# A change to a kernel

A Trainium2 kernel in Tile. Each change is traced through the code before it is run; then its result is given, and at the end why.

## The inputs

From the reference program:

~~~python
D_MODEL = 1024
BATCH = 1
SEQ = 512
DEPTH = 2
HEAD_DIM = 64
NSA_HEADS = 8
NSA_KV_GROUPS = 1
NSA_HPG = NSA_HEADS // NSA_KV_GROUPS
SB_HEADS = 4
SB_HEAD_DIM = 128
ROPE_THETA = 500000.0
ROT_DIM = HEAD_DIM // 4
CMP_BLOCK = 32
CMP_STRIDE = 16
CMP_HIDDEN = 256
SEL_BLOCK = 64
SEL_TOP_N = 8
WINDOW = 512
Q_BLOCK = 128
D_FF = 4 * D_MODEL
RMS_EPS = 1e-6
NSA_W = NSA_HEADS * HEAD_DIM
KV_W = NSA_KV_GROUPS * HEAD_DIM
SB_W = SB_HEADS * SB_HEAD_DIM
IN_W = NSA_W + 6 * KV_W + 3 * NSA_HEADS + 3 * SB_W + 2 * D_MODEL
kernel_name = 'hybrid_nsa_stickbreaking_sqrelu_block'
_drawn_inputs = setup_inputs
def setup_inputs(seed: int = 0) -> dict:
    key = jax.random.key(seed)
    ks = jax.random.split(key, 12)
    f32 = jnp.float32
    def nrm(k, shape, fan_in):
        return jax.random.normal(k, shape, f32) * (fan_in ** -0.5)
    x = jax.random.normal(ks[0], (BATCH, SEQ, D_MODEL), f32)
    positions = jnp.broadcast_to(jnp.arange(SEQ, dtype=jnp.int32)[None, :], (BATCH, SEQ))
    norm_g = 1.0 + 0.05 * jax.random.normal(ks[1], (DEPTH, 4, D_MODEL), f32)
    w_in = nrm(ks[2], (DEPTH, D_MODEL, IN_W), D_MODEL)
    cmp_pe = 0.5 * jax.random.normal(ks[3], (DEPTH, 2, CMP_BLOCK, HEAD_DIM), f32)
    cmp_w1 = nrm(ks[4], (DEPTH, 2, CMP_BLOCK * HEAD_DIM, CMP_HIDDEN), CMP_BLOCK * HEAD_DIM)
    cmp_w2 = nrm(ks[5], (DEPTH, 2, CMP_HIDDEN, HEAD_DIM), CMP_HIDDEN)
    w_nsa_o = nrm(ks[6], (DEPTH, NSA_W, D_MODEL), NSA_W)
    w_sb_o = nrm(ks[7], (DEPTH, SB_W, D_MODEL), SB_W)
    w_out = nrm(ks[8], (DEPTH, D_MODEL, D_MODEL), D_MODEL)
    w_ff1 = nrm(ks[9], (DEPTH, D_MODEL, D_FF), D_MODEL)
    w_ff2 = nrm(ks[10], (DEPTH, D_FF, D_MODEL), D_FF)
    return {'x': x, 'positions': positions, 'norm_g': norm_g, 'w_in': w_in, 'cmp_pe': cmp_pe,
            'cmp_w1': cmp_w1, 'cmp_w2': cmp_w2, 'w_nsa_o': w_nsa_o, 'w_sb_o': w_sb_o,
            'w_out': w_out, 'w_ff1': w_ff1, 'w_ff2': w_ff2}
def setup_inputs(seed=0):
    import zlib
    import numpy as np
    out = dict(_drawn_inputs(seed))
    spreads = {}
    factors = {}
    for name, (base, spread) in spreads.items():
        noise = np.random.default_rng([zlib.crc32(name.encode()), seed]).standard_normal(out[name].shape)
        drawn = base * np.exp(spread * noise) if base else spread * noise
        out[name] = __import__('jax').numpy.asarray(drawn.astype(out[name].dtype))
    for name, factor in factors.items():
        out[name] = (out[name] * factor).astype(out[name].dtype)
    return out
~~~

## The kernel

This version passes the check below. Parts that the changes do not touch are left out, as marked.

~~~python
import numpy as np
from contextlib import ExitStack
import concourse.bass as bass
import concourse.tile as tile
from concourse import mybir
from concourse._compat import with_exitstack
F32 = mybir.dt.float32
F32R = mybir.dt.float32r
I32 = mybir.dt.int32
AF = mybir.ActivationFunctionType
# ... lines 11 to 17 stand in the diff
KT = D // P
DEPTH = 2
EPS = 1e-6
NEG = -1e30
QT = T // P
NC = 31
SHUF = list(range(8, 16)) + list(range(0, 8)) + list(range(16, 32))
C_MASK, C_IDENT, C_CM, C_COL, C_W = 0, 640, 768, 896, 904
# ... lines 26 to 33 left out
def layer_kernel(ctx, tc, xT, pos, gvec, tri, consts, smalls, w_in, w1, w_o, w_out, ff1, ff2, out):
    nc = tc.nc
    V, S, G, E = nc.vector, nc.scalar, nc.gpsimd, nc.tensor
    cp = ctx.enter_context(tc.tile_pool(name="cp", bufs=1))
    sp = ctx.enter_context(tc.tile_pool(name="sp", bufs=1))
    pp = ctx.enter_context(tc.tile_pool(name="pp", bufs=2, space=PSUM))
    dp = ctx.enter_context(tc.tile_pool(name="dp", bufs=1, space=bass.MemoryType.DRAM))
    xsave = dp.tile([P, KT, T], F32, name="xsave")
    BUFS = {"L": 20, "Q": 12, "P": 12, "pt": 4, "t": 4, "f": 4, "sig": 4, "act": 16, "st": 1, "sq": 1, "R": 2}
    def big(tag, name, dt=F32):
        return sp.tile([P, T], dt, tag=tag, bufs=BUFS[tag], name=name)
    def half(name):
        return sp.tile([P, 256], F32, tag="sv", bufs=3, name=name)
    def psum(tag, name):
        return pp.tile([P, T], F32, tag=tag, bufs=2, name=name)
    bank = [0]
    def any_bank(name):
        bank[0] += 1
        return psum(("d", "s", "t", "o")[bank[0] % 4], name)
# ... lines 53 to 58 left out
    mask = cst[:, C_MASK:C_MASK + 640]
    zero = cst[:, C_MASK:C_MASK + 512]
    ident = cst[:, C_IDENT:C_IDENT + P]
    cmask = cst[:, C_CM:C_CM + P].rearrange("p (q c) -> p q c", c=32)
    col = lambda i: cst[:, C_COL + i:C_COL + i + 1]
    invf, sgn, rowvis, one_c = col(0), col(1), col(2), col(3)
# ... lines 65 to 68 left out
    trin = cp.tile([P, P], F32R, name="trin")
    onen = cp.tile([P, P], F32R, name="onen")
    rc = cp.tile([P, P], F32R, name="rc")
# ... lines 72 to 76 left out
        S.activation(trin, tr, AF.Copy, scale=-1.0)
        S.activation(onen, ones, AF.Copy, scale=-1.0)
        S.activation(rc, ones, AF.Copy, scale=0.0)
# ... lines 80 to 92 left out
        S.activation(n, ang, AF.Sin, scale=0.5)
        S.activation(s4, ang, AF.Sin, scale=0.25)
# ... lines 95 to 105 left out
    def gsub(out, a, b):
        G.tensor_tensor(out, a, b, ALU.subtract)
    class Weight:
        def __init__(self, src, tag="w", sub=None):
            raw = sp.tile([P, 1024], F32, tag="wr", bufs=2, name="w_raw")
            nc.sync.dma_start(raw, src)
            if tag == "w":
                h = sp.tile([P, 1024], F32R, tag="wh", bufs=3, name="w_hi")
# ... lines 114 to 123 left out
        def hi(self, k, w=P):
            c = k * w
            return self.h[c // 512][:, c % 512:c % 512 + w]
        def lo(self, k, w=P):
            c = k * w
            return self.l[c // 512][:, c % 512:c % 512 + w]
    def split(hi, lo, src):
        S.activation(hi, src, AF.Copy)
        V.tensor_tensor(lo, src, hi.bitcast(F32), ALU.subtract)
    def three(ps, w, k, act, first, last):
        ah, al = act
        E.matmul(ps, w.hi(k), ah, start=first, stop=False)
        E.matmul(ps, w.hi(k), al, start=False, stop=False)
        return E.matmul(ps, w.lo(k), ah, start=False, stop=last)
    def dense(ps, w, acts, k0=0):
        n = len(acts)
        for k in range(n):
            three(ps, w, k0 + k, acts[k], k == 0, k == n - 1)
    HALVES = (slice(0, 256), slice(256, 512))
# ... lines 143 to 153 stand in the diff
    def rstd_fin(R, acc, c):
        n = c.stop - c.start
        ss = psum("t", "ss")[:, 0:n]
        E.matmul(ss, ones, acc, start=True, stop=True)
        v = half("var")
        y = R[:, c]
        S.activation(y, ss, AF.Ln, scale=1.0 / D, bias=eps_c)
        V.tensor_scalar(v, ss, 1.0 / D, EPS, ALU.mult, ALU.add)
        S.activation(y, y, AF.Exp, scale=-0.5)
        V.tensor_tensor(acc, y, y, ALU.mult)
        V.scalar_tensor_tensor(v, acc, -0.5, v, ALU.mult, ALU.mult)
        V.scalar_tensor_tensor(y, v, 1.5, y, ALU.add, ALU.mult)
    def xsplit(act, xk, g, c):
        h, l = act[0][:, c], act[1][:, c]
        S.activation(h, xk[:, c], AF.Copy, scale=g)
        V.scalar_tensor_tensor(l, xk[:, c], g, h.bitcast(F32), ALU.mult, ALU.subtract)
    def sq_add(acc, src, first, c, eng):
        n = c.stop - c.start
        if first:
            S.activation(acc, src, AF.Square)
        else:
            sq = big("sq", "sq")[:, 0:n]
            S.activation(sq, src, AF.Square)
# ... lines 177 to 212 stand in the diff
                G.tensor_tensor(x[k][:, c], t, xo[k], ALU.add)
                if nxt is not None:
# ... lines 215 to 226 stand in the diff
        V.stream_shuffle(sh, q, SHUF)
        G.tensor_tensor(dst, q, cosT, ALU.mult)
        V.tensor_tensor(sh, sh, sinT, ALU.mult)
        V.tensor_tensor(dst, dst, sh, ALU.add)
    def stack(q, parity, dst):
# ... lines 232 to 235 left out
    class Compress:
        def __init__(self, l, i, R, ps, sml):
# ... lines 238 to 245 left out
            src = kc[:, 0:496].rearrange("p (c k two) -> p k two c", k=8, two=2)
            src2 = kc[:, 16:512].rearrange("p (c k two) -> p k two c", k=8, two=2)
            V.tensor_tensor(blk[:, 0:8, 0:NC], src[:, :, 0, :], pe[:, 0:8, None].to_broadcast([P, 8, NC]), ALU.add)
            V.tensor_tensor(blk[:, 8:16, 0:NC], src2[:, :, 0, :], pe[:, 8:16, None].to_broadcast([P, 8, NC]), ALU.add)
            self.hl = [big("L", f"bhl{i}{j}", F32R).rearrange("p (k s c) -> p k s c", s=2, c=32) for j in range(2)]
            for j in range(2):
# ... lines 252 to 286 stand in the diff
                for j in range(2):
                    E.matmul(po[0:64, 0:32], w2(j), ht[:, 32 * j:32 * j + 32], start=(j == 0), stop=(j == 1))
                S.activation(rc[0:64, 0:32], po[0:64, 0:32], AF.Copy)
                V.tensor_tensor(rc[0:64, 32:64], po[0:64, 0:32], rc[0:64, 0:32].bitcast(F32), ALU.subtract)
                S.activation(rc[64:128, 64:128], rc[0:64, 0:64].bitcast(F32), AF.Copy)
                return rc
            for j in range(2):
                E.matmul(po[0:32, 0:64], ht[:, 32 * j:32 * j + 32], w2(j), start=(j == 0), stop=(j == 1))
            vc = cp.tile([32, P], F32R, tag="vc", bufs=1, name="vc")
# ... lines 296 to 314 stand in the diff
        if l == 0:
            constants(*tab)
# ... lines 317 to 340 stand in the diff
        V.tensor_tensor(gts[0:24], gts[0:24], R[0:24], ALU.mult)
        gate = cp.tile([P, 96], F32, tag="gate", name="gate")
        K1 = [big("L", "K1s", F32R), big("L", "K1w", F32R)]
        K2 = [big("L", "K2s", F32R), big("L", "K2w", F32R)]
        def keys():
# ... lines 346 to 353 left out
        V2 = [big("L", f"V2{b}", F32R).rearrange("p (k s d) -> p k s d", s=2, d=64) for b in range(2)]
        def values():
            pt = psum("t", "v_t")
# ... lines 357 to 359 left out
            for b in range(2):
                S.activation(V2[b][:, :, 0, :], pv[:, :, b, :], AF.Copy)
                V.tensor_tensor(V2[b][:, :, 1, :], pv[:, :, b, :], V2[b][:, :, 0, :].bitcast(F32), ALU.subtract)
            pt = psum("t", "g_t")
            for qt in range(QT):
                E.transpose(pt[:, 24 * qt:24 * qt + 24], gts[0:24, P * qt:P * qt + P], ident[0:24, 0:24])
            S.activation(gate, pt[:, 0:96], AF.Exp, scale=-1.0)
# ... lines 367 to 374 stand in the diff
            rope(qr, q, "f", tab)
            for j in range(2):
                xr = big("L", f"xr{a}{j}", F32R)
                stack(qr, j, xr)
                Xs.append(xr)
            ph, pl = big("P", "qph", F32R), big("P", "qpl", F32R)
            split(ph, pl, q)
            plain.append((ph, pl))
        def scores(a, Sc):
            pc = psum("s", "sc")
            for qt in range(QT):
                for i in range(2):
# ... lines 387 to 411 stand in the diff
            V.tensor_reduce(cm, Sc, AX.X, ALU.max)
            V.tensor_tensor(Sc, Sc, cm[:, :, :, None].to_broadcast(b4), ALU.subtract)
            S.activation(Sc, Sc, AF.Exp, scale=0.125)
            cs = cp.tile([P, QT, 4], F32, tag="cs8", bufs=2, name="cs8")
            V.tensor_reduce(cs, Sc, AX.X, ALU.add)
            V.reciprocal(cs, cs)
# ... lines 418 to 572 stand in the diff
            wo = Weight(w_o[l, m])
            pa = psum("o", "ya")
            dense(pa, wo, o_nsa)
            V.tensor_tensor(sig[0], pa, sig[0], ALU.mult)
            pb = psum("o", "yb")
            dense(pb, wo, o_sb, k0=4)
            V.tensor_tensor(sig[1], pb, sig[1], ALU.mult)
            V.tensor_tensor(sig[0], sig[0], sig[1], ALU.add)
            tg = "Q" if m < 6 else "L"
# ... lines 582 to 589 stand in the diff
            ps = any_bank("wout")
# ... lines 591 to 597 stand in the diff
            hs = []
            def relu2(m, ps):
                r = big("t", "relu")
                V.scalar_tensor_tensor(r, ps, 0.0, R, ALU.max, ALU.mult)
                S.activation(r, r, AF.Square)
                tg = "Q" if m < 6 else "L"
# ... lines 604 to 620 stand in the diff
            for m in range(KT if c < 3 else 5):
                ps = any_bank("ff2")
                dense(ps, Weight(ff2[l, c, m]), hs)
                if c == 0:
                    V.tensor_copy(ffa[m], ps)
                else:
# ... lines 627 to 644 stand in the diff
    c[:, C_MASK + 512:C_MASK + 640] = np.where(p[None, :] <= p[:, None], 0.0, NEG)
    c[:, C_IDENT:C_IDENT + P] = np.eye(P)
    t = np.arange(T).reshape(QT, P)
    cl = 16 * np.arange(32) + 31
    cm = np.where(cl[None, None, :] <= t[:, :, None], 0.0, NEG)
# ... lines 650 to 661 left out
def _layout(x, positions, norm_g, w_in, cmp_pe, cmp_w1, cmp_w2, w_nsa_o, w_sb_o, w_out, w_ff1, w_ff2):
    L = DEPTH
    xT = x[0].T.reshape(KT, P, T).transpose(1, 0, 2)
# ... lines 665 to 667 left out
    ng = w_in[:, :, 896:920].reshape(L, KT, P, 24).transpose(0, 2, 1, 3).reshape(L, P, 192)
    smalls = np.concatenate([pe, w2, ng], axis=2)
    kv = lambda i: np.arange(512 + 64 * i, 576 + 64 * i)
    cols = [np.concatenate([kv(0), kv(1)]), np.concatenate([kv(2), kv(4)]), np.concatenate([kv(3), kv(5)])]
# ... lines 672 to 679 left out
    w1 = cmp_w1.reshape(L, 2, 4, 4, P, 256).transpose(0, 1, 2, 4, 3, 5)
# ... lines 681 to 688 left out
def kernel(**inputs):
# ... lines 690 to 694 left out
    for name, a in host.items():
        arrays[f"in_{name}_dram"] = a
        args.append(nc.dram_tensor(f"in_{name}_dram", a.shape, mybir.dt.from_np(a.dtype), kind="ExternalInput").ap())
    args.append(nc.dram_tensor("out_0_dram", (P, KT, T), F32, kind="ExternalOutput").ap())
# ... lines 699 to 703 left out
~~~

## The check

Each version is built for the chip and then run in the instruction-level simulator with its race detector on. The run must end, and the outputs must be finite and agree with the reference within bounds. A version can fail by a data race, a semaphore race, a deadlock, NaN or inf, wrong values, a read of memory that it has not written, or a refusal by the build. The simulator fills memory that was never written with NaN and refuses most reads of bytes that still belong to an earlier tile. Tile gives a tile its slot at its first write; tiles of one tag take their slots in the order in which the code first writes them, while other ready work may be reordered; a deadlock over slots is found when the kernel is built. The race detector takes semaphore waits and drains, with what follows from them, as order. Queue order serves between TensorE's matmuls and transposes, except in the row-tile case below; on another engine it does not order a compute instruction's write after an earlier compute instruction's read, whatever the distance. It also counts as data races, when nothing orders them, two engines on one PSUM bank and 32-partition quadrant, reads included; two matmuls from different row tiles of one tiling mode into one bank and quadrant; and two Pool instructions in which different Q7 cores both read or both write the same 16 partitions, the cores being counted from each operand's start partition. A wait on an engine's compute instruction covers its earlier compute instructions. Most reads of SBUF or PSUM bytes last written under another tensor's name are refused, padding included.

## Change 1, to the kernel above

~~~diff
--- before.py
+++ after.py
@@ -11,7 +11,9 @@
 ALU = mybir.AluOpType
 AX = mybir.AxisListType
 PSUM = bass.MemoryType.PSUM
-PRIO = 2000
+LEAD = 2
+FILL_NSA = 4
+FILL_SB = (3, 3)
 P = 128
 T = 512
 D = 1024
@@ -143,11 +145,10 @@
     FULL = (slice(0, 512),)
     def cols(acts, c):
         return [(h[:, c], l[:, c]) for h, l in acts]
-    def dense_head(group, acts, halves):
-        for c in halves:
-            for k in range(KT):
-                for ps, w in group:
-                    three(ps[:, c], w, k, (acts[k][0][:, c], acts[k][1][:, c]), k == 0, k == KT - 1)
+    def head_step(group, acts, c, ks):
+        for k in ks:
+            for ps, w in group:
+                three(ps[:, c], w, k, (acts[k][0][:, c], acts[k][1][:, c]), k == 0, k == KT - 1)
     def gcol(l, n, k):
         c = (l * 4 + n) * KT + k
         return gv[:, c:c + 1]
@@ -177,36 +178,35 @@
             eng.tensor_tensor(acc, acc, sq, ALU.add)
     def new_acts():
         return [(big("act", f"ah{k}", F32R), big("act", f"al{k}", F32R)) for k in range(KT)]
-    def tail(l, n, mixed, acc, psrc, group, acts, prev, src, nxt):
+    def tail(l, n, mixed, acc, load, acts, prev, src, nxt, head):
+        group = (5, 6, 7)
         na = new_acts() if nxt is not None else None
-        ws = {}
-        pst = {}
         R = big("R", "Rpost")
         R2 = big("R", "Rpre") if nxt is not None else None
-        for hf, c in enumerate(HALVES):
-            xo = []
-            if src is not None:
-                for j in range(4):
-                    t = big("sig", "x_old").rearrange("p (a t) -> p a t", a=2)
-                    nc.sync.dma_start(t, src[:, 2 * j:2 * j + 2, c])
-                    xo += [t[:, 0, :], t[:, 1, :]]
-                if hf == 0:
-                    for k in range(KT):
-                        x[k] = big("L", f"x{k}")
+        ws = [load(m) for m in group]
+        pst = [psum("s" if m == 7 else "o", f"tail{m}") for m in group]
+        def products(hf, i):
+            c = HALVES[hf]
+            dense(pst[i][:, c], ws[i], cols(acts, c))
+        def evacuate(hf, i):
+            c = HALVES[hf]
+            m, ps = group[i], pst[i][:, c]
+            if prev is None:
+                V.tensor_copy(mixed[m][:, c], ps)
             else:
-                xo = [x[k][:, c] for k in range(KT)]
-            for m in group:
-                if hf == 0:
-                    ws[m] = psrc(m)
-                    pst[m] = psum("o" if m != group[-1] else "s", f"tail{m}")
-                ps = pst[m][:, c]
-                dense(ps, ws[m], cols(acts, c))
-                if prev is None:
-                    V.tensor_copy(mixed[m][:, c], ps)
-                else:
-                    V.tensor_tensor(mixed[m][:, c], ps, prev[m][:, c], ALU.add)
-                sq_add(acc[:, c], mixed[m][:, c], False, c, V)
-            rstd_fin(R, acc[:, c], c)
+                V.tensor_tensor(mixed[m][:, c], ps, prev[m][:, c], ALU.add)
+            sq_add(acc[:, c], mixed[m][:, c], False, c, V)
+        def old(hf):
+            if src is None:
+                return [x[k][:, HALVES[hf]] for k in range(KT)]
+            r = []
+            for j in range(4):
+                t = big("sig", "x_old").rearrange("p (a t) -> p a t", a=2)
+                nc.sync.dma_start(t, src[:, 2 * j:2 * j + 2, HALVES[hf]])
+                r += [t[:, 0, :], t[:, 1, :]]
+            return r
+        def residual(hf, xo):
+            c = HALVES[hf]
             for k in range(KT):
                 t = big("t", "pn")[:, 0:256]
                 V.scalar_tensor_tensor(t, mixed[k][:, c], gcol(l, n, k), R[:, c], ALU.mult, ALU.mult)
@@ -215,12 +215,42 @@
                     xsplit(na[k], x[k], gcol(nxt[0], nxt[1], k), c)
                 else:
                     nc.sync.dma_start(out[:, k, c], x[k][:, c])
-            if nxt is not None:
-                acc2 = half("acc2")
-                for k in range(KT):
-                    sq_add(acc2, x[k][:, c], k == 0, c, V)
-                rstd_fin(R2, acc2, c)
-        return na, R2
+        def squares(hf):
+            c = HALVES[hf]
+            acc2 = half("acc2")
+            for k in range(KT):
+                sq_add(acc2, x[k][:, c], k == 0, c, V)
+            return acc2
+        for i in range(3):
+            products(0, i)
+            evacuate(0, i)
+        xo = old(0)
+        if src is not None:
+            for k in range(KT):
+                x[k] = big("L", f"x{k}")
+        products(1, 0)
+        rstd_fin(R, acc[:, HALVES[0]], HALVES[0])
+        evacuate(1, 0)
+        hd = head() if nxt is not None else None
+        residual(0, xo)
+        for i in (1, 2):
+            products(1, i)
+            evacuate(1, i)
+        xo = old(1)
+        if nxt is None:
+            rstd_fin(R, acc[:, HALVES[1]], HALVES[1])
+            residual(1, xo)
+            return None
+        head_step(hd, na, HALVES[0], (0, 1))
+        rstd_fin(R, acc[:, HALVES[1]], HALVES[1])
+        residual(1, xo)
+        a2 = squares(0)
+        head_step(hd, na, HALVES[0], range(2, KT))
+        head_step(hd, na, HALVES[1], (0, 1, 2))
+        rstd_fin(R2, a2, HALVES[0])
+        a2 = squares(1)
+        head_step(hd, na, HALVES[1], range(3, KT))
+        return na, R2, hd, lambda: rstd_fin(R2, a2, HALVES[1])
     def rope(dst, q, tag, tab):
         cosT, sinT = tab
         sh = big(tag, "rope_sh")
@@ -252,35 +282,36 @@
                 b = blk[:, 8 * j:8 * j + 8, :]
                 S.activation(self.hl[j][:, :, 0, :], b, AF.Copy)
                 V.tensor_tensor(self.hl[j][:, :, 1, :], b, self.hl[j][:, :, 0, :].bitcast(F32), ALU.subtract)
-            self.ph = None
-        def step(self, us):
-            if self.ph is None:
-                self.ph = psum("s", "cmp_h")[0:64, 0:256]
-            for u in us:
-                w = Weight(w1[self.l, self.i, u], sub=V if u % 2 else None)
-                for kk in range(4):
-                    k = u * 4 + kk
-                    lhs = self.hl[k // 8][:, k % 8, :, :].rearrange("p s c -> p (s c)")
-                    E.matmul(self.ph, lhs, w.hi(kk, 256), start=(k == 0), stop=False)
-                    E.matmul(self.ph, lhs, w.lo(kk, 256), start=False, stop=(k == 15))
-        def finish(self):
-            l, i, ph = self.l, self.i, self.ph
-            hs = big("t", "cmp_hs")[0:32, 0:256]
-            S.activation(hs, ph[32:64], AF.Copy)
-            V.tensor_tensor(hs, ph[0:32], hs, ALU.add)
-            u3 = big("t", "cmp_u3")[0:32, 0:256]
-            S.activation(u3, hs, AF.Square)
+            self.ph = psum("s", "cmp_h")[0:64, 0:256]
+        def load(self, u):
+            self.w = Weight(w1[self.l, self.i, u], sub=V if u % 2 else None)
+        def step(self, u):
+            for kk in range(4):
+                k = u * 4 + kk
+                lhs = self.hl[k // 8][:, k % 8, :, :].rearrange("p s c -> p (s c)")
+                E.matmul(self.ph, lhs, self.w.hi(kk, 256), start=(k == 0), stop=False)
+                E.matmul(self.ph, lhs, self.w.lo(kk, 256), start=False, stop=(k == 15))
+            if u == 3:
+                self.hs = big("t", "cmp_hs")[0:64, 0:256]
+                S.activation(self.hs, self.ph, AF.Copy)
+        def gelu(self):
+            pt = psum("t", "cmp_t")
+            for j in range(2):
+                E.transpose(pt[:, 64 * j:64 * j + 64], self.hs[:, P * j:P * j + P], ident[0:64, 0:64])
+            ht = cp.tile([P, 64], F32, tag="cmt", bufs=2, name="cmp_ht")
+            u3 = cp.tile([P, 64], F32, tag="cmu", bufs=1, name="cmp_u3")
+            V.tensor_reduce(ht.rearrange("p (j c) -> p j c", j=2), pt[:, 0:128].rearrange("p (j s c) -> p j c s", j=2, s=2),
+                            AX.X, ALU.add)
+            S.activation(u3, ht, AF.Square)
             V.tensor_scalar(u3, u3, 0.044715, 1.0, ALU.mult, ALU.add)
-            V.tensor_tensor(u3, u3, hs, ALU.mult)
+            V.tensor_tensor(u3, u3, ht, ALU.mult)
             S.activation(u3, u3, AF.Exp, scale=-2.0 * 0.7978845608028654)
             V.tensor_scalar(u3, u3, 1.0, None, ALU.add)
             V.reciprocal(u3, u3)
-            V.tensor_tensor(hs, hs, u3, ALU.mult)
-            pt = psum("t", "cmp_t")
-            for j in range(2):
-                E.transpose(pt[:, 32 * j:32 * j + 32], hs[:, P * j:P * j + P], ident[0:32, 0:32])
-            ht = cp.tile([P, 64], F32, tag="cmt", bufs=2, name="cmp_ht")
-            V.tensor_copy(ht, pt[:, 0:64])
+            V.tensor_tensor(ht, ht, u3, ALU.mult)
+            self.ht = ht
+        def finish(self):
+            i, ht = self.i, self.ht
             po = psum("t", "cmp_o")
             w2 = lambda j: self.sml[:, S_W2 + i * 128 + 64 * j:S_W2 + i * 128 + 64 * j + 64]
             if i == 0:
@@ -296,19 +327,53 @@
             S.activation(vc[:, 0:64], po[0:32, 0:64], AF.Copy)
             V.tensor_tensor(vc[:, 64:128], po[0:32, 0:64], vc[:, 0:64].bitcast(F32), ALU.subtract)
             return vc
-    def layer(l, acts, R):
-        def unit(u, tag="w"):
-            return Weight(w_in[l, u], tag)
-        def proj(u):
+    class Filler:
+        def __init__(self):
+            self.gens, self.late, self.n = [], [], 0
+        def add(self, gen):
+            self.gens.append(gen)
+        def run(self, n):
+            while n > 0 and self.gens:
+                try:
+                    next(self.gens[0])
+                    n -= 1
+                    self.n += 1
+                except StopIteration:
+                    self.gens.pop(0)
+                while self.late and self.late[0][0] <= self.n:
+                    self.late.pop(0)[1]()
+        def later(self, n, fn):
+            self.late.append((self.n + n, fn))
+        def until(self, done):
+            while not done():
+                if self.gens:
+                    self.run(1)
+                else:
+                    self.late.pop(0)[1]()
+    def head_in(l):
+        return lambda: [(psum(tg, f"head{u}"), Weight(w_in[l, u], wt))
+                        for u, (tg, wt) in enumerate((("d", "P"), ("d", "P"), ("t", "w")))]
+    def head_ff(l):
+        return lambda: [(psum(tg, f"ffh{m}"), Weight(ff1[l, m], wt))
+                        for m, (tg, wt) in enumerate((("d", "P"), ("d", "P"), ("t", "w")))]
+    def layer(l, acts, R, heads, fin):
+        fill = Filler()
+        def product(u, done):
             ps = psum("d", f"proj{u}")
-            dense(ps, unit(u), acts)
-            return ps
-        if l == 0:
-            for c in HALVES:
-                acc = half("acc0")
-                for k in range(KT):
-                    sq_add(acc, x[k][:, c], k == 0, c, V)
-                rstd_fin(R, acc, c)
+            w = Weight(w_in[l, u])
+            for k in range(KT):
+                ah, al = acts[k]
+                E.matmul(ps, w.hi(k), ah, start=(k == 0), stop=False)
+                yield
+                E.matmul(ps, w.hi(k), al, start=False, stop=False)
+                yield
+                E.matmul(ps, w.lo(k), ah, start=False, stop=(k == KT - 1))
+                if k == KT - 1:
+                    done(ps)
+                yield
+        def run(gen, n=24):
+            for _ in range(n):
+                next(gen)
         sml = big("pt", "sml")
         nc.sync.dma_start(sml[:, 0:S_W], smalls[l])
         tab = big("sig", "cosT"), big("sig", "sinT")
@@ -317,24 +382,24 @@
         else:
             for i in range(2):
                 nc.sync.dma_start(tab[i], rsave[:, i, :])
-        heads = [(psum(tg, f"head{u}"), unit(u, wt)) for u, (tg, wt) in enumerate((("d", "P"), ("d", "P"), ("o", "w")))]
-        dense_head(heads, acts, FULL if l == 0 else HALVES)
-        kk, vv = big("t", "kk"), big("t", "vv")
-        V.tensor_tensor(kk, heads[1][0], R, ALU.mult)
-        V.tensor_tensor(vv, heads[2][0], R, ALU.mult)
-        ck = Compress(l, 0, R, heads[0][0], sml)
-        cv = Compress(l, 1, R, heads[0][0], sml)
         gw = sml[:, S_NG:S_NG + 192].rearrange("p (k c) -> p k c", c=24)
         gwt = big("pt", "gw", F32R).rearrange("p (k s c) -> p k s c", s=2, c=32)
         S.activation(gwt[:, :, 0, 0:24], gw, AF.Copy)
         V.tensor_tensor(gwt[:, :, 1, 0:24], gw, gwt[:, :, 0, 0:24].bitcast(F32), ALU.subtract)
         V.tensor_scalar(gwt[:, :, :, 24:32], zero.rearrange("p (k s c) -> p k s c", s=2, c=32)[:, :, :, 24:32], 0.0, None,
                         ALU.mult)
-        pg = psum("d", "ng")
+        pg = psum("o", "ng")
         for k in range(KT):
             lhs = gwt[:, k, :, :].rearrange("p s c -> p (s c)")
             E.matmul(pg[0:64], lhs, acts[k][0], start=(k == 0), stop=False)
             E.matmul(pg[0:64], lhs, acts[k][1], start=False, stop=(k == KT - 1))
+            if k == 4:
+                fin()
+        ck = Compress(l, 0, R, heads[0][0], sml)
+        kk, vv = big("t", "kk"), big("t", "vv")
+        V.tensor_tensor(kk, heads[1][0], R, ALU.mult)
+        V.tensor_tensor(vv, heads[2][0], R, ALU.mult)
+        cv = Compress(l, 1, R, heads[0][0], sml)
         gts = big("pt", "gts")
         S.activation(gts[0:24], pg[32:56], AF.Copy)
         V.tensor_tensor(gts[0:24], pg[0:24], gts[0:24], ALU.add)
@@ -367,8 +432,8 @@
             V.tensor_scalar(gate, gate, 1.0, None, ALU.add)
             V.reciprocal(gate, gate)
         Xs, plain = [], []
-        def queries(a):
-            ps = proj(3 + a)
+        def queries(ps):
+            a = len(plain)
             q = big("f", "q")
             V.tensor_tensor(q, ps, R, ALU.mult)
             qr = big("f", "qr")
@@ -387,25 +452,38 @@
                     E.matmul(pc[:, P * qt:P * qt + P], plain[a][i][:, P * qt:P * qt + P], rc, start=(i == 0), stop=(i == 1))
             o = 2 * (a % 2)
             V.tensor_reduce(Sc[:, :, o:o + 2, :], pc.rearrange("p (q h s c) -> p q h c s", q=QT, h=2, s=2), AX.X, ALU.add)
+        q = product(3, queries)
+        run(q, 6)
         keys()
-        queries(0)
-        ck.step((0, 1))
+        for u in range(4):
+            ck.load(u)
+            run(q, 6 if u < 2 else 3)
+            ck.step(u)
         values()
-        ck.step((2, 3))
-        queries(1)
-        rc = ck.finish()
-        cv.step((0, 1))
-        queries(2)
-        cv.step((2, 3))
+        q = product(4, queries)
+        run(q, 6)
+        for u in range(4):
+            cv.load(u)
+            run(q, 4)
+            cv.step(u)
+            if u == 1:
+                ck.gelu()
+        run(q, 2)
+        ck.finish()
+        q = product(5, queries)
+        run(q, 12)
+        cv.gelu()
+        run(q, 12)
         vc = cv.finish()
-        queries(3)
-        Scs = []
-        for g in range(2):
-            Scs.append(cp.tile([P, QT, 4, 32], F32, tag="Sc", bufs=2, name="Sc"))
-            scores(2 * g, Scs[g])
-            scores(2 * g + 1, Scs[g])
+        Scs = [cp.tile([P, QT, 4, 32], F32, tag="Sc", bufs=2, name="Sc") for _ in range(2)]
+        scores(0, Scs[0])
+        q = product(6, queries)
+        run(q, 8)
+        scores(1, Scs[0])
+        run(q, 16)
         gate = gate.rearrange("p (q h b) -> p q h b", q=QT, h=8)
-        def cmp_softmax(g, Sc):
+        def cmp_softmax(g):
+            Sc = Scs[g]
             b4 = [P, QT, 4, 32]
             V.tensor_tensor(Sc, Sc, cmask[:, :, None, :].to_broadcast(b4), ALU.add)
             cm = cp.tile([P, QT, 4], F32, tag="cm8", bufs=2, name="cm8")
@@ -418,155 +496,236 @@
             V.tensor_tensor(cs, cs, gate[:, :, 4 * g:4 * g + 4, 0], ALU.mult)
             V.tensor_scalar(cs[:, 0, :], cs[:, 0, :], rowvis, None, ALU.mult)
             V.tensor_tensor(Sc, Sc, cs[:, :, :, None].to_broadcast(b4), ALU.mult)
-        def attend(g, X, Sc):
-            o = [(big("L", f"onh{p}", F32R), big("L", f"onl{p}", F32R)) for p in range(2)]
-            for qt in range(QT):
-                n = (qt + 1) * P
-                qs = slice(qt * P, qt * P + P)
-                po = psum("o", "o_nsa")
-                for b in range(2):
-                    mx = cp.tile([P, 4], F32, tag="mx", bufs=4, name="mx")
-                    sm4 = cp.tile([P, 4], F32, tag="sm4", bufs=4, name="sm4")
-                    pr = []
-                    for h in range(4):
-                        s = psum("s", "s")
-                        E.matmul(s[:, :n], X[h][:, qs], K1[b][:, :n], start=True, stop=False)
-                        E.matmul(s[:, :n], X[h][:, qs], K2[b][:, :n], start=False, stop=True)
-                        pb = big("P", "P")
-                        V.tensor_tensor_reduce(pb[:, :n], s[:, :n], mask[:, 640 - n:640], 1.0, -3e38, ALU.add, ALU.max,
-                                               accum_out=mx[:, h:h + 1])
-                        pr.append(pb)
-                    V.tensor_scalar(mx, mx, -0.125, None, ALU.mult)
-                    for h in range(4):
-                        S.activation(pr[h][:, :n], pr[h][:, :n], AF.Exp, scale=0.125, bias=mx[:, h:h + 1],
-                                     accum_out=sm4[:, h:h + 1])
-                    V.reciprocal(sm4, sm4)
-                    V.tensor_tensor(sm4, sm4, gate[:, qt, 4 * g:4 * g + 4, 1 + b], ALU.mult)
-                    for h in range(4):
-                        if qt < 9:
-                            V.tensor_scalar(pr[h][:, :n], pr[h][:, :n], sm4[:, h:h + 1], None, ALU.mult)
-                        else:
-                            G.tensor_tensor(pr[h][:, :n], pr[h][:, :n], sm4[:, h:h + 1].to_broadcast([P, n]), ALU.mult)
-                    for kt in range(qt + 1):
-                        pt = psum("t", "p_t")
-                        for h in range(4):
-                            E.transpose(pt[:, P * h:P * h + P], pr[h][:, P * kt:P * kt + P], ident)
-                        ph, pl = big("pt", "pth", F32R), big("pt", "ptl", F32R)
-                        split(ph, pl, pt)
-                        v = V2[b][:, kt, :, :].rearrange("p s d -> p (s d)")
-                        E.matmul(po, v, ph, start=(b == 0 and kt == 0), stop=False)
-                        E.matmul(po, v, pl, start=False, stop=False)
-                pt = psum("t", "pc_t")
-                for h in range(4):
-                    E.transpose(pt[0:32, P * h:P * h + P], Sc[:, qt, h, :], ident)
-                ph, pl = big("pt", "pch", F32R), big("pt", "pcl", F32R)
-                split(ph[0:32], pl[0:32], pt[0:32])
-                E.matmul(po, vc, ph[0:32], start=False, stop=False)
-                E.matmul(po, vc, pl[0:32], start=False, stop=True)
-                lo = big("t", "o_lo")
-                S.activation(lo[0:64], po[64:128], AF.Copy)
-                of = big("t", "o_f")
-                ov = of[:, 0:256].rearrange("p (a q) -> p a q", a=2)
-                pov = po.rearrange("p (a j q) -> p a j q", a=2, j=2)
-                lov = lo.rearrange("p (a j q) -> p a j q", a=2, j=2)
-                for j in range(2):
-                    V.tensor_tensor(ov[64 * j:64 * j + 64], pov[0:64, :, j, :], lov[0:64, :, j, :], ALU.add)
-                for a in range(2):
-                    split(o[a][0][:, qs], o[a][1][:, qs], ov[:, a, :])
-            return o
+        sb_in = {}
         def sb_project(h):
             qkv = []
-            for i in range(3):
-                ps = proj(7 + 3 * h + i)
+            def take(ps):
+                i = len(qkv)
                 th, tl = big("Q", f"sb{i}h", F32R), big("Q", f"sb{i}l", F32R)
                 f = big("f", "sbf")
+                qkv.append((th, tl))
                 if i == 0:
                     V.scalar_tensor_tensor(f, ps, 128.0 ** -0.5, R, ALU.mult, ALU.mult)
                 else:
                     V.tensor_tensor(f, ps, R, ALU.mult)
-                if i == 2:
+                if i < 2:
+                    S.activation(th, f, AF.Copy)
+                    gsub(tl, f, th.bitcast(F32))
+                    return
+                def turn():
                     pt = psum("d", "sbv_t")
                     for kt in range(QT):
                         E.transpose(pt[:, P * kt:P * kt + P], f[:, P * kt:P * kt + P], ident)
                     split(th, tl, pt)
-                else:
-                    S.activation(th, f, AF.Copy)
-                    gsub(tl, f, th.bitcast(F32))
-                qkv.append((th, tl))
-            return qkv
-        def sb_attend(h, qkv):
-            (qh, ql), (kh, kl), (vh, vl) = qkv
-            sps, zs = {}, {}
-            tg = "P" if h % 2 == 0 else "L"
-            shi = [big(tg, f"sph{j}", F32R) for j in range(3)]
-            slo = [big(tg, f"spl{j}", F32R) for j in range(3)]
-            loc = {0: (0, 0), 1: (1, 0), 3: (1, 384), 2: (2, 0)}
-            for kb in (3, 2, 1, 0):
-                q0 = kb * P
-                n = T - q0
-                ks = slice(q0, q0 + P)
-                z = psum("s" if kb % 2 else "t", "z")
-                zs[kb] = z
-                E.matmul(z[:, :n], kh[:, ks], qh[:, q0:], start=True, stop=False)
-                E.matmul(z[:, :n], kh[:, ks], ql[:, q0:], start=False, stop=False)
-                E.matmul(z[:, :n], kl[:, ks], qh[:, q0:], start=False, stop=True)
-                e = big("t", "sbe")
-                S.activation(e[:, :n], z[:, :n], AF.Abs)
-                S.activation(e[:, :n], e[:, :n], AF.Exp, scale=-1.0)
-                S.activation(e[:, :n], e[:, :n], AF.Ln, bias=one_c)
-                V.scalar_tensor_tensor(e[:, :n], z[:, :n], 0.0, e[:, :n], ALU.max, ALU.add)
-                G.affine_select(e[:, :P], e[:, :P], [[1, P]], ALU.is_gt, 0.0, base=0, channel_multiplier=-1)
-                j, off = loc[kb]
-                hi, lo = shi[j][:, off:off + n], slo[j][:, off:off + n]
-                split(hi, lo, e[:, :n])
-                sps[kb] = (hi, lo)
-                E.matmul(z[:, :n], trin, hi, start=False, stop=False, skip_group_check=True)
-                E.matmul(z[:, :n], trin, lo, start=False, stop=(kb == 3), skip_group_check=True)
-                for kb2 in range(kb + 1, 4):
-                    o2 = (kb2 - kb) * P
-                    for w, i in enumerate(sps[kb2]):
-                        E.matmul(z[:, o2:n], onen, i, start=False, stop=(kb2 == 3 and w == 1), skip_group_check=True)
-            po = psum("o", "o_sb")
-            for kb in (3, 2, 1, 0):
-                q0 = kb * P
-                n = T - q0
-                ks = slice(q0, q0 + P)
-                a = big("t", "sba")
-                last_exp = S.activation(a[:, :n], zs[kb][:, :n], AF.Exp)
-                G.affine_select(a[:, :P], a[:, :P], [[1, P]], ALU.is_gt, 0.0, base=0, channel_multiplier=-1)
-                ah, al = big("pt", "sah", F32R), big("pt", "sal", F32R)
-                V.tensor_copy(ah[:, :n], a[:, :n])
-                V.tensor_tensor(al[:, :n], a[:, :n], ah[:, :n].bitcast(F32), ALU.subtract)
-                E.matmul(po[:, q0:], vh[:, ks], ah[:, :n], start=(kb == 3), stop=False, skip_group_check=True)
-                E.matmul(po[:, q0:], vh[:, ks], al[:, :n], start=False, stop=False, skip_group_check=True)
-                E.matmul(po[:, q0:], vl[:, ks], ah[:, :n], start=False, stop=(kb == 0), skip_group_check=True)
-            oh, ol = big("L", f"osh{h}", F32R), big("L", f"osl{h}", F32R)
-            split(oh, ol, po)
-            return (oh, ol), last_exp
+                    sb_in[h] = qkv
+                fill.later(8, turn)
+            for i in range(3):
+                fill.add(product(7 + 3 * h + i, take))
+        sigs = {}
         def gate_project(m):
-            sig = []
-            for i in range(2):
-                ps = proj(19 + 2 * m + i)
+            s2 = []
+            def take(ps):
                 s = big("sig", "sig")
                 V.tensor_tensor(s, ps, R, ALU.mult)
-                sig.append(s)
-            return sig
-        sb_in = {0: sb_project(0), 1: sb_project(1)}
-        sigs = {0: gate_project(0), 1: gate_project(1)}
+                s2.append(s)
+                sigs[m] = s2
+            for i in range(2):
+                fill.add(product(19 + 2 * m + i, take))
+        sb_project(0)
+        sb_project(1)
+        gate_project(0)
+        groups = [(g, qt, b) for g in range(2) for qt in range(QT) for b in range(2)]
+        pend = {}
+        def nsa_scores(j, heads):
+            g, qt, b = groups[j]
+            n = (qt + 1) * P
+            qs = slice(qt * P, qt * P + P)
+            if 0 in heads:
+                mx = cp.tile([P, 4], F32, tag="mx", bufs=4, name="mx")
+                sm4 = cp.tile([P, 4], F32, tag="sm4", bufs=4, name="sm4")
+                pend[j] = ([], mx, sm4)
+            pr, mx, sm4 = pend[j]
+            for h in heads:
+                s = psum("s", "s")
+                X = Xs[4 * g + h]
+                E.matmul(s[:, :n], X[:, qs], K1[b][:, :n], start=True, stop=False)
+                E.matmul(s[:, :n], X[:, qs], K2[b][:, :n], start=False, stop=True)
+                pb = big("P", "P")
+                V.tensor_tensor_reduce(pb[:, :n], s[:, :n], mask[:, 640 - n:640], 1.0, -3e38, ALU.add, ALU.max,
+                                       accum_out=mx[:, h:h + 1])
+                pr.append(pb)
+            if 3 in heads:
+                V.tensor_scalar(mx, mx, -0.125, None, ALU.mult)
+                for h in range(4):
+                    S.activation(pr[h][:, :n], pr[h][:, :n], AF.Exp, scale=0.125, bias=mx[:, h:h + 1],
+                                 accum_out=sm4[:, h:h + 1])
+                V.reciprocal(sm4, sm4)
+                V.tensor_tensor(sm4, sm4, gate[:, qt, 4 * g:4 * g + 4, 1 + b], ALU.mult)
+                for h in (3, 0, 1, 2):
+                    if h == 3 and qt >= 2:
+                        G.tensor_tensor(pr[h][:, :n], pr[h][:, :n], sm4[:, h:h + 1].to_broadcast([P, n]), ALU.mult)
+                    else:
+                        V.tensor_scalar(pr[h][:, :n], pr[h][:, :n], sm4[:, h:h + 1], None, ALU.mult)
+        items = []
+        for j, (g, qt, b) in enumerate(groups):
+            items += [(j, kt) for kt in range(qt + 1)]
+            if b == 1:
+                items.append((j, "c"))
+        banks, probs = {}, {}
+        def nsa_turn(it):
+            j, kt = it
+            g, qt, b = groups[j]
+            pt = psum("t", "p_t")
+            ph, pl = big("pt", "pth", F32R), big("pt", "ptl", F32R)
+            if kt == "c":
+                for h in range(4):
+                    E.transpose(pt[0:32, P * h:P * h + P], Scs[g][:, qt, h, :], ident)
+                split(ph[0:32], pl[0:32], pt[0:32])
+            else:
+                for h in (0, 1, 2, 3):
+                    E.transpose(pt[:, P * h:P * h + P], pend[j][0][h][:, P * kt:P * kt + P], ident)
+                split(ph, pl, pt)
+            probs[it] = (ph, pl)
         o_nsa = []
-        with tc.high_priority(offset=PRIO):
-            for g in range(2):
-                cmp_softmax(g, Scs[g])
-                o_nsa += attend(g, Xs[4 * g:4 * g + 4], Scs[g])
+        def nsa_values(it):
+            j, kt = it
+            g, qt, b = groups[j]
+            ph, pl = probs.pop(it)
+            if b == 0 and kt == 0:
+                banks[g, qt] = psum("o", "o_nsa")
+            po = banks[g, qt]
+            if kt != "c":
+                v = V2[b][:, kt, :, :].rearrange("p s d -> p (s d)")
+                E.matmul(po, v, ph, start=(b == 0 and kt == 0), stop=False)
+                E.matmul(po, v, pl, start=False, stop=False)
+                return
+            E.matmul(po, vc, ph[0:32], start=False, stop=False)
+            E.matmul(po, vc, pl[0:32], start=False, stop=True)
+            if qt == 0:
+                o_nsa.extend((big("L", f"onh{p}", F32R), big("L", f"onl{p}", F32R)) for p in range(2))
+            qs = slice(qt * P, qt * P + P)
+            lo, of = big("t", "o_lo"), big("t", "o_f")
+            S.activation(lo[0:64], po[64:128], AF.Copy)
+            ov = of[:, 0:256].rearrange("p (a q) -> p a q", a=2)
+            pov = po.rearrange("p (a j q) -> p a j q", a=2, j=2)
+            lov = lo.rearrange("p (a j q) -> p a j q", a=2, j=2)
+            for i in range(2):
+                V.tensor_tensor(ov[64 * i:64 * i + 64], pov[0:64, :, i, :], lov[0:64, :, i, :], ALU.add)
+            for a in range(2):
+                h, lw = o_nsa[2 * g + a]
+                split(h[:, qs], lw[:, qs], ov[:, a, :])
+        nsa_scores(0, (0, 1))
+        fill.run(6)
+        nsa_scores(0, (2, 3))
+        scores(2, Scs[1])
+        fill.run(6)
+        nsa_scores(1, (0, 1))
+        scores(3, Scs[1])
+        fill.run(6)
+        nsa_scores(1, (2, 3))
+        fill.run(6)
+        cmp_softmax(0)
+        def turn(i):
+            nsa_turn(items[i])
+            j, kt = items[i]
+            if kt != "c" and j + 2 < len(groups):
+                c = groups[j][1] + 1
+                hs = tuple(range(4 * kt // c, 4 * (kt + 1) // c))
+                if hs:
+                    nsa_scores(j + 2, hs)
+            if (j, kt) == (5, 0):
+                cmp_softmax(1)
+        for i in range(LEAD):
+            turn(i)
+            fill.run(4)
+        for i, (j, kt) in enumerate(items):
+            if i + LEAD < len(items):
+                turn(i + LEAD)
+            fill.run(FILL_NSA)
+            nsa_values((j, kt))
+        fill.until(lambda: 0 in sb_in)
+        gate_project(1)
+        blocks = [(h, kb) for h in range(4) for kb in (3, 2, 1, 0)]
+        zs, sps, spt, accs, aps = {}, {}, {}, {}, {}
+        loc = {0: (0, 0), 1: (1, 0), 3: (1, 384), 2: (2, 0)}
+        def sb_scores(i):
+            h, kb = blocks[i]
+            fill.until(lambda: h in sb_in)
+            (qh, ql), (kh, kl), _ = sb_in[h]
+            q0 = kb * P
+            n = T - q0
+            ks = slice(q0, q0 + P)
+            z = psum("s" if i % 2 else "t", "z")
+            zs[i] = z
+            E.matmul(z[:, :n], kh[:, ks], qh[:, q0:], start=True, stop=False)
+            E.matmul(z[:, :n], kh[:, ks], ql[:, q0:], start=False, stop=False)
+            E.matmul(z[:, :n], kl[:, ks], qh[:, q0:], start=False, stop=True)
+            e = big("t", "sbe")
+            S.activation(e[:, :n], z[:, :n], AF.Abs)
+            S.activation(e[:, :n], e[:, :n], AF.Exp, scale=-1.0)
+            S.activation(e[:, :n], e[:, :n], AF.Ln, bias=one_c)
+            V.scalar_tensor_tensor(e[:, :n], z[:, :n], 0.0, e[:, :n], ALU.max, ALU.add)
+            G.affine_select(e[:, :P], e[:, :P], [[1, P]], ALU.is_gt, 0.0, base=0, channel_multiplier=-1)
+            j, off = loc[kb]
+            if kb != 1:
+                spt[h, j] = big("P", f"sph{j}", F32R), big("P", f"spl{j}", F32R)
+            hi, lo = spt[h, j][0][:, off:off + n], spt[h, j][1][:, off:off + n]
+            split(hi, lo, e[:, :n])
+            sps[h, kb] = (hi, lo)
+        def sb_sums(i):
+            h, kb = blocks[i]
+            n = T - kb * P
+            z = zs[i]
+            for k2 in range(3, kb, -1):
+                o2 = (k2 - kb) * P
+                for s in sps[h, k2]:
+                    E.matmul(z[:, o2:n], onen, s, start=False, stop=False, skip_group_check=True)
+            hi, lo = sps[h, kb]
+            E.matmul(z[:, :n], trin, hi, start=False, stop=False, skip_group_check=True)
+            E.matmul(z[:, :n], trin, lo, start=False, stop=True, skip_group_check=True)
+            a = big("t", "sba")
+            ex = S.activation(a[:, :n], z[:, :n], AF.Exp)
+            G.affine_select(a[:, :P], a[:, :P], [[1, P]], ALU.is_gt, 0.0, base=0, channel_multiplier=-1)
+            ah, al = big("pt", "sah", F32R), big("pt", "sal", F32R)
+            V.tensor_copy(ah[:, :n], a[:, :n])
+            V.tensor_tensor(al[:, :n], a[:, :n], ah[:, :n].bitcast(F32), ALU.subtract)
+            aps[i] = (ah, al)
+            return ex
         o_sb = []
-        for h in range(4):
-            oh, last_exp = sb_attend(h, sb_in[h])
-            o_sb.append(oh)
-            if h < 2:
-                sb_in[h + 2] = sb_project(h + 2)
+        def sb_values(i):
+            h, kb = blocks[i]
+            vh, vl = sb_in[h][2]
+            q0 = kb * P
+            n = T - q0
+            ks = slice(q0, q0 + P)
+            if kb == 3:
+                accs[h] = psum("o", "o_sb")
+            po = accs[h]
+            ah, al = aps.pop(i)
+            E.matmul(po[:, q0:], vh[:, ks], ah[:, :n], start=(kb == 3), stop=False, skip_group_check=True)
+            E.matmul(po[:, q0:], vh[:, ks], al[:, :n], start=False, stop=False, skip_group_check=True)
+            E.matmul(po[:, q0:], vl[:, ks], ah[:, :n], start=False, stop=(kb == 0), skip_group_check=True)
+            if kb == 0:
+                oh, ol = big("L", f"osh{h}", F32R), big("L", f"osl{h}", F32R)
+                split(oh, ol, po)
+                o_sb.append((oh, ol))
+                if h < 2:
+                    sb_project(h + 2)
+        n = len(blocks)
+        last_exp = None
+        for i in range(n + 3):
+            if i < n:
+                sb_scores(i)
+            fill.run(FILL_SB[0])
+            if 2 <= i < n + 2:
+                last_exp = sb_sums(i - 2)
+            fill.run(FILL_SB[1])
+            if i >= 3:
+                sb_values(i - 3)
+        fill.until(lambda: not fill.gens and not fill.late)
         merged = []
         for m in range(KT):
-            sig = sigs.pop(m) if m in sigs else gate_project(m)
+            sig = sigs.pop(m)
             with tc.issue_after(last_exp.ins):
                 for s in sig:
                     S.activation(s, s, AF.Sigmoid)
@@ -582,8 +741,10 @@
             mh, ml = big(tg, f"mh{m}", F32R), big(tg, f"ml{m}", F32R)
             split(mh, ml, sig[0])
             merged.append((mh, ml))
+            if m + 2 < KT:
+                gate_project(m + 2)
+                fill.run(48)
         exp_table()
-        TG = [5, 6, 7]
         mixed = [big("L", f"mix{m}") for m in range(KT)]
         acc = big("st", "macc")
         for m in range(5):
@@ -591,7 +752,8 @@
             dense(ps, Weight(w_out[l, m]), merged)
             S.activation(mixed[m], ps, AF.Copy)
             sq_add(acc, mixed[m], m == 0, FULL[0], V)
-        acts, R = tail(l, 1, mixed, acc, lambda m: Weight(w_out[l, m]), TG, merged, None, xT if l == 0 else xsave, (l, 2))
+        acts, R, hd, fin = tail(l, 1, mixed, acc, lambda m: Weight(w_out[l, m]), merged, None, xT if l == 0 else xsave,
+                                (l, 2), head_ff(l))
         ffa = [big("L", f"ffa{m}") for m in range(KT)]
         acc = None
         for c in range(4):
@@ -604,17 +766,13 @@
                 hh, hl = big(tg, f"hh{m}", F32R), big(tg, f"hl{m}", F32R)
                 split(hh, hl, r)
                 hs.append((hh, hl))
-            m0 = 0
-            if c == 0:
-                hd = [(psum(tg, f"ffh{m}"), Weight(ff1[l, m], wt))
-                      for m, (tg, wt) in enumerate((("d", "P"), ("d", "P"), ("t", "w")))]
-                dense_head(hd, acts, HALVES)
-                for m in range(3):
-                    relu2(m, hd[m][0])
-                m0 = 3
-            for m in range(m0, KT):
-                ps = any_bank("ff1")
+            for m in range(3 if c == 0 else 0, KT):
+                ps = psum("s", "ff1") if c == 0 and m == 3 else any_bank("ff1")
                 dense(ps, Weight(ff1[l, c * KT + m]), acts)
+                if c == 0 and m == 3:
+                    fin()
+                    for i in range(3):
+                        relu2(i, hd[i][0])
                 relu2(m, ps)
             if c == 3:
                 acc = big("st", "facc")
@@ -627,18 +785,30 @@
                     V.tensor_tensor(ffa[m], ps, ffa[m], ALU.add)
                 if c == 3:
                     sq_add(acc, ffa[m], m == 0, FULL[0], V)
-        acts, R = tail(l, 3, ffa, acc, lambda m: Weight(ff2[l, 3, m]), TG, hs, ffa, None,
-                       (l + 1, 0) if l + 1 < DEPTH else None)
-        if l + 1 < DEPTH:
+        last = l + 1 == DEPTH
+        r = tail(l, 3, ffa, acc, lambda m: Weight(ff2[l, 3, m]), hs, ffa, None, None if last else (l + 1, 0),
+                 None if last else head_in(l + 1))
+        if not last:
             for k in range(KT):
                 nc.sync.dma_start(xsave[:, k, :], x[k])
-        return acts, R
-    acts = new_acts()
-    for k in range(KT):
-        xsplit(acts[k], x[k], gcol(0, 0, k), FULL[0])
-    R = big("R", "R0")
-    for l in range(DEPTH):
-        acts, R = layer(l, acts, R)
+        return r
+    with tc.manual_schedule(engines={mybir.EngineType.PE}):
+        acts = new_acts()
+        for k in range(KT):
+            xsplit(acts[k], x[k], gcol(0, 0, k), FULL[0])
+        R = big("R", "R0")
+        accs = []
+        for c in HALVES:
+            a = half("acc0")
+            for k in range(KT):
+                sq_add(a, x[k][:, c], k == 0, c, V)
+            accs.append(a)
+        hd = head_in(0)()
+        head_step(hd, acts, FULL[0], range(KT))
+        rstd_fin(R, accs[0], HALVES[0])
+        nxt = acts, R, hd, lambda: rstd_fin(R, accs[1], HALVES[1])
+        for l in range(DEPTH):
+            nxt = layer(l, *nxt)
 def _consts():
     c = np.zeros((P, C_W), np.float32)
     p = np.arange(P)
~~~

### Trace

1. The hunks, in order.
- `PRIO` gives way to `LEAD`, `FILL_NSA`, `FILL_SB`.
- `dense_head` becomes `head_step`, one column range and a set of `k` per call.
- `tail` is cut into closures and starts the next head group; tags "o", "s", "d", "t" (PSUM), "R", "P", "wh", "sig", "sv".
- `Compress` takes `ph` (tag "s") in its constructor; `hs` grows to 64 partitions; `gelu` works after the transpose on `cmt` and a new `cmu`.
- `Filler`, `product`, `head_in` (third bank now "t"), `head_ff` are added.
- `pg` moves from "d" to "o"; `fin()` runs at `k == 4`; `ck` is built before `kk`, `vv`.
- Queries are interleaved with `keys`, `values` and the compress steps; `rc = ck.finish()` loses its assignment.
- `attend` and `sb_attend` become pipelines; `sph`/`spl` always use "P".
- Gate projections, the FF head and `fin` are rewired; everything is wrapped in `tc.manual_schedule` for PE.

2. `manual_schedule`. The steps below take the stricter reading, TensorE in code order, so a slot wait on a later TensorE instruction is a cycle.

3. Halves in one PSUM tile. `dense(pst[i][:, c], ...)` closes half 0 (`stop` at k = 7) and `evacuate(0, i)` reads it before half 1 opens with `start=True`. The Trainium skill, "PSUM — Partial Sum Buffer", states that such a start clears the bank's bits but keeps the data. In `tail` the head calls run half 0 at k 0–1, then 2–7, then half 1 at 0–2, then 3–7. Half 0 is complete before half 1 clears the bits; the matmuls in between target other tiles.

4. Readers of `R`. Layer 0: `rstd_fin` writes half 0, `fin()` writes half 1 inside the `pg` loop, and `Compress(l, 0, R, ...)` comes afterwards. In FF, `fin()` precedes `relu2(i, hd[i][0])`. Tag "R" (2): `Rpost` and `Rpre` replace tiles whose last readers (`take`, `relu2`, `residual`) are earlier in code. In `tail`, `rstd_fin(R, acc[:, HALVES[1]])` follows all three `evacuate(1, i)`, so the sum is whole.

5. PSUM "t" in `tail` (2 slots). First writes: `ss` half 0, head 2, `ss` half 1, `ss` for `R2`, `ss` of `fin`. Head 2 holds one slot until `vv` or `relu2(2, ...)`; each `ss` takes the other after two non-TensorE readers of the previous one. In FF the m = 3 bank is forced to "s", so `fin` finds that slot free. From m = 4 `any_bank` may pick "d" or "t", whose readers were already emitted.

6. Weights. Tag "wh" has 3 slots. `tail` loads three, then `head()` loads a fourth, which waits for `ws[0]`; its last matmul is `products(1, 0)`, emitted just before. "o" holds `tail5`, `tail6`; `pg` follows both evacuations. In the query phase the sequence is W3, ck0, ck1, ck2, with W3 live throughout. ck2 is the fourth tile: W3 and ck1 hold two slots, ck0 frees after `ck.step(0)`, earlier on TensorE. A strictly rotating slot would wait on W3; slots come from whichever tile is released, and the passing `tail` order is not relied on here. The allocation of the low halves and the "P" branch is left out.

7. Generator counts. `product` yields 24 times, `done` before the last. Unit 3: 6+6+6+3+3 = 24. Unit 4: 6+16+2 = 24. Unit 5: 12+12. Unit 6: 8+16. `scores(0)` and `scores(1)` need `plain[0]`, `plain[1]`, present; `scores(2)`, `scores(3)` come after unit 6. `finish` for `i == 0` returns the outer `rc`, so `scores` reads the same tile.

8. `gelu`. `hs` is [64, 256]; each transpose gives [128, 64] in columns 64j, ordered s then c, matching "p (j s c)". The reduce over s fills `ht` as (j, c), the layout `finish` reads with `ht[:, 32 * j:32 * j + 32]`. GELU is elementwise. All 64 rows of `ph` are matmul outputs. Tag "s": `ck.ph`, `cv.ph` are first written in `step(0)` and released by the copy at `u == 3`.

9. SBUF "t" (4). `kk`, `vv`, `ck.hs`, `cv.hs` plus whatever the unseen constructor and `keys` take; those lines are left out. `keys()` precedes `ck.hs`, `values()` precedes `cv.hs`.

10. "P" (12) in NSA. `plain` holds 8. Group 0 adds 4: 12. `scores(2)` releases down to `plain[3]`, `scores(3)` follows `nsa_scores(1, (0, 1))`. Then groups j, j+1 and part of j+2 are live: at most 12. For c = 3, `hs` gives (0), (1), (2, 3); for c = 4 one head each; every group gets heads 0–3 before `turn` reaches it. `cmp_softmax(1)` at (5, 0) precedes item (9, "c"); `cmp_softmax(0)` runs before item 2.

11. "pt" (4) with `LEAD = 2`. `turn(i + 2)` is emitted before `nsa_values(i)`, so three pairs, six tiles, seem live. Does TensorE stall in a cycle? The transposes of i+2 write PSUM "t", whose slot was freed by the split of item i. The split of i+2 waits for the tiles of item i, freed by `nsa_values(i)`. Between lie `nsa_scores` and four fill steps. A score matmul needs an "s" slot, read by a VectorE reduce. Up to four heads run in one `turn` (c = 1), so head 2 needs the reduce of head 0, emitted after the split's VectorE subtract. Only PE is fixed; VectorE work that is ready may be reordered, so the reduce can pass the blocked subtract. Case: i = 0 turns item 2, "c", no scores; item 3 (c = 2) scores two heads into two slots. No four-head turn occurs at depth three except (8, 0), (9, 0), which rest on that reordering.

12. Fill in NSA. Queued: 7 + 1 products, 192 steps; available 24 + 8 + 4·48 = 224, so `turn` for heads 0, 1 fires. "Q" holds 12 tiles exactly. "f" (4): the deferred `f` lives 8 steps. "d": `sbv_t` is written while one product is open, the other slot being freed by `take`. `sig` tiles follow `tab`, released after the last `rope`.

13. Stick-breaking. `z` alternates "t", "s"; `sb_scores(i)` writes while i−2 and i−1 are live: i and i−2 share a tag with 2 slots, i−4 is already read. Bits stay set from the first full-width start, so `onen` and `trin` accumulate. `accs[h]`: the kb = 3 start clears the bank; later blocks overwrite new columns and add on old ones. "P": three pairs per head, two heads overlap: 12. `sb_project(2)` is added at i = 6, after the last readers of head 0's "Q" tiles; `fill.until` at i = 8 drains it, including `late`. `loc[3]` creates tile (h, 1), which kb = 1 reuses in columns 0–383.

14. Merge. `sigs[m + 2]` is filled by 48 steps, two products; StopIteration costs no count. Four `sig` tiles at most.

15. Weighing. No unwritten read, broken accumulation group or illegal operand was found. The riskiest access is the `split` into `pth`/`ptl` with six tiles against four slots: its release, `nsa_values((j, kt))`, needs only TensorE work whose slots VectorE can free out of order. A slot deadlock there is the possible fault; the forecast is a pass.

Verdict before the run: it passes the check (chance of passing: 62 in 100).

### Result

The version passed the check.

## Why change 1 passed

A near version deadlocked:

~~~text
DeadlockException: Deadlock detected!
Tile ss_4561 (needed by I-4562, InstMatmult from kernel.py::158) is waiting for a slot of tag 't' of pool 'pp' (bufs=2); all of that tag's slots are held by ff1_4530, ffh2_4163.
Tile w_hi_4715 (needed by I-4717, InstActivation from kernel.py::117) is waiting for a slot of tag 'wh' of pool 'sp' (bufs=3); all of that tag's slots are held by w_hi_4601, w_hi_4639, w_hi_4677.
Tile w_raw_4783 (needed by I-4784, InstDMACopy from kernel.py::113) is waiting for a slot of tag 'wr' of pool 'sp' (bufs=2); all of that tag's slots are held by w_raw_4713, w_raw_4751.
[cut]
~~~

From that version to this one:

~~~diff
--- before.py
+++ after.py
@@ -768,5 +768,5 @@
                 hs.append((hh, hl))
             for m in range(3 if c == 0 else 0, KT):
-                ps = any_bank("ff1")
+                ps = psum("s", "ff1") if c == 0 and m == 3 else any_bank("ff1")
                 dense(ps, Weight(ff1[l, c * KT + m]), acts)
                 if c == 0 and m == 3:
~~~

The tightest place is PSUM tag "t" (`bufs=2`) at the start of FF. `ffh2` holds one slot until `relu2(i, hd[i][0])` reads it at i = 2. That read takes all of `R`, whose second half is written by the deferred `fin()`, and `fin()` needs a "t" slot for `ss`. The line `ps = psum("s", "ff1") if c == 0 and m == 3 else any_bank("ff1")` keeps the second slot free; `tail7`, on "s", is already evacuated.

The near version used `any_bank` there. After the five printed `wout` calls the counter stands at 5; this call raises it to 6, and 6 % 4 = 2 selects "t". The message agrees: `ss_4561` waits while `ff1_4530` and `ffh2_4163` hold both slots. Both are released by `relu2`, which reads `R`, which waits for `ss`. The `w_hi_4715` and `w_raw_4783` waits likely only queue behind this cycle.

The rule is Tile's, as the check states it and the message shows: slots are given at first write, in code order within a tag, so a holder must not depend on a later tile that needs its slot. A deadlock found at build gives no program.

The kernel before the change also had `ffh2` on "t" and `any_bank("ff1")`, but `tail` finished `R` first and `relu2` of the heads preceded m = 3. Behaviour on a chip: not run.

The trace in hindsight. Step 5 decided it: "the m = 3 bank is forced to "s"". Step 15 ranked the "pt" split as riskiest instead.

Step 10 is false in "`plain` holds 8. Group 0 adds 4: 12": `scores(0)` and `scores(1)` had already released `plain[0]` and `plain[1]`, so 4 + 4 = 8 are live. Step 12's "7 + 1 products" is 6 + 2; the 192 steps stand.

Steps 2 and 11 rested on a guess about `manual_schedule`, steps 6 and 9 on left-out lines. The pass settles these for this build: no slot cycle arose on "pt", "wh" or SBUF "t", including turns (8, 0) and (9, 0).

To carry over. When a normalisation step that allocates a PSUM tile is deferred past other matmuls, list every tile of its tag that is live at that point, evaluating any rotating bank counter by hand. Check that at least one slot is not held by a tile whose reader needs the deferred result.
